# A change to a kernel

A Trainium2 kernel in raw Bass. Each change is traced through the code before it is run; then its result is given, and at the end why.

## The inputs

From the reference program:

~~~python
D_MODEL = 1024
BATCH = 1
SEQ = 512
DEPTH = 2
D_MIX = D_MODEL
GROUP = D_MIX // 4
HEAD_DIM = 64
N_HEADS = GROUP // HEAD_DIM
D_IN = 10 * GROUP
CONV_WIDTH = 31
RET_CHUNK = 128
RET_ROT_THETA = 10000.0
MOBA_BLOCK = 256
MOBA_TOPK = 3
MOBA_QCHUNK = 64
ROPE_THETA = 500000.0
ROT_DIM = HEAD_DIM // 4
POOL_WINDOWS = (2, 4, 8, 16)
POOL_GROUP = GROUP // len(POOL_WINDOWS)
D_FF = -(-8 * D_MODEL // (3 * 256)) * 256
NEG = -1e30
kernel_name = "hybrid_parallel_conv_ret_moba_pool"
_drawn_inputs = setup_inputs
def setup_inputs(seed: int = 0) -> dict:
    key = jax.random.key(seed)
    ks = jax.random.split(key, 24)
    f32 = jnp.float32
    nrm = lambda k, shp, sc: jax.random.normal(k, shp, f32) * sc
    L = DEPTH
    return {
        "x": nrm(ks[0], (BATCH, SEQ, D_MODEL), 1.0),
        "attn_pre_g": 1.0 + nrm(ks[1], (L, D_MODEL), 0.05),
        "w_in": nrm(ks[2], (L, D_MODEL, D_IN), D_MODEL ** -0.5),
        "conv_w": nrm(ks[3], (L, CONV_WIDTH, GROUP), CONV_WIDTH ** -0.5),
        "conv_b": nrm(ks[4], (L, GROUP), 0.02),
        "conv_ln_g": 1.0 + nrm(ks[5], (L, GROUP), 0.05),
        "conv_ln_b": nrm(ks[6], (L, GROUP), 0.02),
        "ret_gn_g": 1.0 + nrm(ks[7], (L, GROUP), 0.05),
        "ret_gn_b": nrm(ks[8], (L, GROUP), 0.02),
        "pool_w": nrm(ks[9], (L, len(POOL_WINDOWS), POOL_GROUP, POOL_GROUP), POOL_GROUP ** -0.5),
        "pool_b": nrm(ks[10], (L, GROUP), 0.02),
        "pool_scale": 1.0 + nrm(ks[11], (L, GROUP), 0.1),
        "w_out": nrm(ks[12], (L, D_MIX, D_MODEL), D_MIX ** -0.5),
        "attn_post_g": 1.0 + nrm(ks[13], (L, D_MODEL), 0.05),
        "ffn_pre_g": 1.0 + nrm(ks[14], (L, D_MODEL), 0.05),
        "w_gate": nrm(ks[15], (L, D_MODEL, D_FF), D_MODEL ** -0.5),
        "w_up": nrm(ks[16], (L, D_MODEL, D_FF), D_MODEL ** -0.5),
        "w_down": nrm(ks[17], (L, D_FF, D_MODEL), D_FF ** -0.5),
        "ffn_post_g": 1.0 + nrm(ks[18], (L, D_MODEL), 0.05),
    }
def setup_inputs(seed=0):
    import zlib
    import numpy as np
    out = dict(_drawn_inputs(seed))
    spreads = {}
    factors = {'conv_ln_b': 4.734, 'ret_gn_b': 5.349, 'pool_b': 2.938}
    for name, (base, spread) in spreads.items():
        noise = np.random.default_rng([zlib.crc32(name.encode()), seed]).standard_normal(out[name].shape)
        drawn = base * np.exp(spread * noise) if base else spread * noise
        out[name] = __import__('jax').numpy.asarray(drawn.astype(out[name].dtype))
    for name, factor in factors.items():
        out[name] = (out[name] * factor).astype(out[name].dtype)
    return out
~~~

## The kernel

This version passes the check below. Parts that the changes do not touch are left out, as marked.

~~~python
import math
from contextlib import ExitStack
import concourse.bass as bass
from concourse import mybir
F32 = mybir.dt.float32
F16 = mybir.dt.float16
BF16 = mybir.dt.bfloat16
I32 = mybir.dt.int32
ALU = mybir.AluOpType
ACT = mybir.ActivationFunctionType
AX_X = mybir.AxisListType.X
P = 128
DM = 1024
S = 512
L = 2
KT = DM // P
HALF = S // 2
NT = S // P
G = DM // 4
HD = 64
NH = G // HD
CW = 31
FF = 2816
FT = FF // P
WINDOWS = (2, 4, 8, 16)
SLOT = 2048
PARTS = 4
RAW = SLOT // PARTS
NRAW = 4
RING = 8
W_SCALE = 1024.0
A_SCALE = 32.0
UNSCALE = 1.0 / (W_SCALE * A_SCALE)
RSQRT_MAGIC = float(0x5F3759DF)
RS = -8192.0
RN = -1024.0 / 27.0
CONV_A, CONV_G, MQ, MK, MV, RQ, RK, RV, POOL, RG = range(10)
# ... lines 38 to 40 left out
N_IN, N_OUT, N_GU, N_DN = 10, 4, FT, FT // 2
# ... lines 42 to 44 left out
SLOTS = DN0 + N_DN
GU_HEAD = 4
DN_TAIL = 4
HALVES = ((0, 1), (2, 3))
TILES = (0, 1, 2, 3)
# ... lines 50 to 64 left out
PAIR = (0, 2, 6, 4)
# ... lines 66 to 68 left out
for slot, tiles in UNITS:
# ... lines 70 to 89 left out
AT = [dict(AT0) for _ in range(L)]
PAR = {}
PAR_COLS = 0
for name, cols in (("cw", 2 * CW), ("cb", 2),
                   ("lng", 2), ("lnb", 2), ("gng", 2), ("gnb", 2), ("pb", 2), ("ps", 2)):
# ... lines 95 to 100 left out
for name, _, cols, _ in PARX_FROM:
    PARX[name] = PARX_COLS
    PARX_COLS += cols
CST = {}
CST_COLS = 0
for name, cols in (("ident", P), ("tri", P), ("ident16", P // 2),
                   ("neg16", P // 2), ("rqc", NT * NH * 32), ("rqs", NT * NH * 32),
                   ("rkc", NT * NH * 32), ("rks", NT * NH * 32), ("mc", NT * NH * 8), ("ms", NT * NH * 8),
                   ("adj", 2 * 16)):
    CST[name] = CST_COLS
    CST_COLS += cols
def trunk_program(nc, x, weights, params, gains, pool_w, consts, out):
    with ExitStack() as ctx:
        def sb(name, shape, dt=F32):
            return ctx.enter_context(nc.sbuf_tensor(name, shape, dt))
        def sem(name):
            return ctx.enter_context(nc.semaphore(name))
        xs = sb("xs", [P, NT, DM])
# ... lines 119 to 121 left out
        gbc = sb("gbc", [P, 2, DM])
        sink = sb("sink", [P, DM], BF16)
        gt = sb("gt", [P, 2, HALF])[:, :, :]
        raw = sb("raw", [P, NRAW, RAW])
        ring = sb("ring", [P, RING, 2, SLOT], F16)
        U = sb("U", [P, FT * S])
# ... lines 128 to 133 left out
        ps = ctx.enter_context(nc.psum_tensor("ps", [P, 8 * 512], F32))
        bank = [ps[:, 512 * i:512 * (i + 1)] for i in range(8)]
        def C(name):
            at = CST[name]
# ... lines 138 to 141 left out
        fT = U[:, :].bitcast(F16).rearrange("p (h f t) -> p h f t", h=2, f=FT)
        def carve(buf, sizes):
            at, got = 0, []
# ... lines 145 to 150 left out
        ycat = ycat_w.bitcast(F16).rearrange("p (h k t) -> p h k t", h=2, k=KT)
        ubuf = ubuf_w.rearrange("p (c t) -> p c t", c=2)
# ... lines 153 to 178 left out
        state = state_w.rearrange("p (c e) -> p c e", c=2)
# ... lines 180 to 183 left out
        (rsx, rst, rsy, nmr, nms, sums, rinv, bst, mvr, cst_st, cmv, ssq, nv, ny, nh) = carve(
            small, [10, 10, 10, 10, 8, 8, 8, 48, 16, 12, 4, 8, 8, 8, 4])
# ... lines 186 to 189 left out
        def tok(t):
            return slice(P * t, P * (t + 1))
# ... lines 192 to 202 left out
        gain_in = [sem(f"gain_in{b}") for b in range(2)]
        consts_in = sem("consts_in")
        params_in = sem("params_in")
        maps_in = sem("maps_in")
        x_in = [sem(f"x_in{t}") for t in range(NT)]
        hi_split = sem("hi_split")
        lo_split = sem("lo_split")
        unit_done = sem("unit_done")
        mqT_sb = sem("mqT_sb")
        dve_tick = sem("dve_tick")
        setup_done = sem("setup_done")
        y_sq = sem("y_sq")
        x_upd = sem("x_upd")
# ... lines 216 to 269 left out
        mY_ps = sem("mY_ps")
        moba_hi = sem("moba_hi")
        moba_y = sem("moba_y")
        sil_done = sem("sil_done")
# ... lines 274 to 279 stand in the diff
            return l * NU + UNIT_AT[(slot, 2 * s + 1)] + 1
        def tile_no(l, slot, t):
            return l * NU + UNIT_AT[(slot, t)] + 1
        def slot_free(n):
            return l_of(n) * NU + LAST_OF[n % SLOTS] + 1
        def l_of(n):
            return n // SLOTS
        def hs(l, s):
            return 2 * l + s + 1
        def ts(l, t):
            return NT * l + t + 1
        def ths(l, t, h):
            return NH * (NT * l + t) + h + 1
# ... lines 293 to 302 left out
        def yno(kind, l, t):
            return NT * (2 * l + (kind == "fpost")) + t
# ... lines 305 to 310 left out
        def _(sp):
            def gain_load(g, l):
                sp.dma_start(gbc[:, g % 2, :], gains[l, g, :, :]).then_inc(gain_in[g % 2], 16)
            for t in range(2):
                sp.dma_start(xs[:, t, :], x[tok(t), :]).then_inc(x_in[t], 16)
            gain_load(1, 0)
            sp.dma_start(ident, consts[:, 0:P]).then_inc(ident_in, 16)
            for n in range(PARTS * L * SLOTS):
                l, at = n // (PARTS * SLOTS), n % (PARTS * SLOTS)
                if n == PARTS:
                    sp.dma_start(par[:, :, :], params).then_inc(params_in, 16)
                if n >= NRAW:
                    sp.wait_ge(lo_split, n - NRAW + 1)
                sp.dma_start(raw[:, n % NRAW, :], weights[n, :, :]).then_inc(
                    raw_in[n % NRAW], 16)
                if n == 2 * PARTS - 1:
                    for t in range(2, NT):
                        sp.dma_start(xs[:, t, :], x[tok(t), :]).then_inc(x_in[t], 16)
                if n == 3 * PARTS - 1:
                    sp.dma_start(cst[:, P:], consts[:, P:]).then_inc(consts_in, 16)
                    sp.wait_ge(dve_tick, 1)
                    for i in range(L):
                        for g in range(4):
                            r = slice(HD * (g % 2), HD * (g % 2) + HD)
                            sp.dma_start(bd[r, i, g // 2, r], pool_w[i, g, :, :]).then_inc(maps_in, 16)
                if at == PARTS * (GU0 + 3) - 1:
                    sp.wait_ge(mPT_ps, ths(l, NT - 1, NH - 1))
                    gain_load(0, l)
                    sp.wait_ge(mPV, ths(l, NT - 1, NH - 1))
                    gain_load(3, l)
                if at == PARTS * (GU0 + 20) - 1:
                    sp.wait_ge(x_upd, yno("post", l, NT - 1) + 1)
                    gain_load(2, l)
# ... lines 344 to 353 stand in the diff
            pool.wait_ge(params_in, 16)
            for l in range(L):
                for name, source, cols, scale in PARX_FROM:
                    nc.gpsimd.tensor_scalar(parx[:, l, PARX[name]:PARX[name] + cols],
                                            par[:, l, PAR[source]:PAR[source] + cols], scale, 1.0, ALU.mult,
                                            ALU.mult).then_inc(setup_done, 1)
            for l in range(L):
                cw = par[:, l, PAR["cw"]:PAR["cw"] + 2 * CW]
                nc.gpsimd.tensor_scalar(cw, cw, 0.5 * UNSCALE, 1.0, ALU.mult, ALU.mult).then_inc(setup_done, 1)
            pool.wait_ge(setup_done, SCALED)
            for l in range(L):
                pbs = parx[:, l, PARX["pbs"]:PARX["pbs"] + 2]
                nc.gpsimd.tensor_tensor(pbs, pbs, par[:, l, PAR["ps"]:PAR["ps"] + 2],
                                        ALU.mult).then_inc(setup_done, 1)
        @block.tensor
        def _(pe):
            mm = nc.tensor.matmul
            freed_by = [None] * 8
            def take(b, sem, value):
                if freed_by[b] is not None:
                    pe.wait_ge(*freed_by[b])
                freed_by[b] = (sem, value)
            def split3(dst, w, a, first, last, weights_still, **kw):
                for i, (pw, pa) in enumerate(((0, 0), (0, 1), (1, 0))):
                    st, mv_ = (w[pw], a[pa]) if weights_still else (a[pa], w[pw])
                    ins = mm(dst, st, mv_, start=first and i == 0, stop=last and i == 2, **kw)
                return ins
            def transpose(dst, src):
                return nc.tensor.transpose(dst, src, ident)
            def last_read(l, slot, s):
                if slot >= GU0:
                    return f_sb, fno(l, slot - GU0, 2 * s)
                return {CONV_A: (hb_sb, hs(l, s)), CONV_G: (glu_th, hs(l, s)), RQ: (rot_done, 2 * hs(l, s) - 1),
                        RK: (rot_done, 2 * hs(l, s)), RV: (rv_sb, hs(l, s)), POOL: (pool_u, hs(l, s)),
                        MQ: (mq_sb, hs(l, s)), MK: (mk_sb, hs(l, s)), MV: (mv_sb, hs(l, s)),
                        RG: (ret_g, hs(l, s))}[slot]
            def unit(l, i, between):
                slot, tiles = UNITS[i]
                s, t = tiles[0] // 2, tiles[0]
                if FIRST_OF[slot] == i:
                    pe.wait_ge(lo_split, PARTS * (l * SLOTS + slot + 1))
                wide = slot < OUT0 or GU0 <= slot < DN0
                w = [ring[:, (l * SLOTS + slot) % RING, p, :].rearrange(
                    "p (k n) -> p k n", k=KT if wide else 2) for p in range(2)]
                pre = {0: "pre", GU0: "fpre"}.get(slot)
                if pre:
                    pe.wait_ge(h_lo, xno(pre, l, tiles[-1]) + 1)
                if slot < OUT0:
                    b = unit_bank(slot, s)
                    take(b, *last_read(l, slot, s))
                    for c in range(2):
                        for k in range(KT):
                            between(KT * c + k)
                            if slot in TOKEN_MAJOR:
                                cols, rows = slice(0, G), tok(2 * s + c)
                            else:
                                cols, rows = slice(P * c, P * (c + 1)), half(s)
                            last = split3(b256(b)[:, c, :], [w[0][:, k, cols], w[1][:, k, cols]],
                                          [hT[:, 0, k, rows], hT[:, 1, k, rows]],
                                          k == 0, k == KT - 1, slot not in TOKEN_MAJOR)
                elif wide:
                    f = slot - GU0
                    dst = gu_tiles(f, tiles)
                    for b in ([unit_bank(slot, s)] if len(tiles) == 2 else [2 * (f % 2), 2 * (f % 2) + 1]):
                        take(b, *last_read(l, slot, s))
                    for c in range(2):
                        for k in range(KT):
                            between(KT * c + k)
                            cols = slice(P * c, P * (c + 1))
                            last = split3(dst[c], [w[0][:, k, cols], w[1][:, k, cols]],
                                          [hT[:, 0, k, span(tiles)], hT[:, 1, k, span(tiles)]],
                                          k == 0, k == KT - 1, True)
                else:
                    kind, n = ("post", slot - OUT0) if slot < GU0 else ("fpost", slot - DN0)
                    if kind == "post" and t % 2 == 0:
                        pe.wait_ge((moba_y, conv_y, ret_y, pool_y)[n], hs(l, s))
# ... lines 430 to 446 stand in the diff
                pe.wait_ge(xn_sb, n + 1)
                for b in (PAIR[t], PAIR[t] + 1):
                    take(b, h_lo, n + 1)
                for k in range(KT):
                    last = transpose(b128(PAIR[t] + k // 4)[:, k % 4, :], xn[t % 2][:, P * k:P * (k + 1)])
                last.then_inc(hT_ps, 1)
            def rows_of(h):
                return slice(HD * (h % 2), HD * (h % 2) + HD)
            def ret_T(l, t):
                pe.wait_ge(rot_done, 2 * hs(l, t // 2))
                take(4, retT_sb, ts(l, t))
                for q in range(2):
                    for c in range(2):
                        last = transpose(b128(4)[:, 2 * q + c, :], qk[:, q, t % 2, P * c:P * (c + 1)])
                last.then_inc(retT_ps, 1)
            def ret_S(l, t):
# ... lines 463 to 465 left out
                for h in range(NH):
                    r = rows_of(h)
                    last = mm(b128((6, 4)[h % 2])[:, h // 2, :], rT[r, 2 + h // 2, :], rT[r, h // 2, :],
                              start=True, stop=True)
                last.then_inc(retS_ps, 1)
            def ret_O(l, t):
                pe.wait_ge(retS_sb, 2 * ts(l, t))
                pe.wait_ge(rv_sb, hs(l, t // 2))
                if t:
                    pe.wait_ge(state_sb, (NT - 1) * l + t)
                take(5, retO_sb, ts(l, t))
                o = bank[5][:, 0:NH * HD].rearrange("p (h e) -> p h e", h=NH)
                for c in range(2):
                    for h in (2 * c, 2 * c + 1):
                        last = mm(o[:, h, :], sm[:, h, :], rv[:, t, HD * h:HD * (h + 1)], start=h == 0,
                                  stop=t == 0 and h == NH - 1, skip_group_check=True)
                    if t:
                        last = mm(bank[5][:, P * c:P * (c + 1)], rT[:, c, :], state[:, c, :], start=False,
                                  stop=c == 1, skip_group_check=True)
                if t < NT - 1:
                    take(6, state_sb, (NT - 1) * l + t + 1)
                    for c in range(2):
                        pc = slice(P * c, P * (c + 1))
                        last = mm(b128(6)[:, c, :], qk[:, 1, t % 2, pc], rv[:, t, pc], start=True, stop=True)
                last.then_inc(retO_ps, 1)
            def to_channels(b, src, done):
                for c in range(2):
                    for t in range(2):
                        last = transpose(b256(b)[:, c, tok(t)], src[:, t, P * c:P * (c + 1)])
                last.then_inc(done, 1)
# ... lines 496 to 499 left out
            def conv_T(l, s):
                pe.wait_ge(conv_sb, hs(l, s))
                take(5, convN_sb, 2 * hs(l, s))
                for t in range(2):
                    for c in range(2):
                        last = transpose(b256(5)[:, t, P * c:P * (c + 1)], cacc[:, c, tok(t)])
                last.then_inc(convT_ps, 1)
# ... lines 507 to 510 left out
            def pool_Y(l, s):
                pe.wait_ge(pool_sb, hs(l, s))
                pe.wait_ge(maps_in, 16 * 4 * L)
                take(6, pool_y32, 2 * hs(l, s))
                for c in range(2):
                    last = mm(b256(6)[:, c, :], bd[:, l, c, :], pooled[:, c, :], start=True, stop=True)
                last.then_inc(poolY_ps, 1)
            def moba_T(l, t):
                pe.wait_ge(mrot, hs(l, t // 2))
                take(4, mkT_sb, ts(l, t))
                for q in range(2):
                    for c in range(2):
                        last = transpose(b128(4)[:, 2 * q + c, :], mqk[:, q, t % 2, P * c:P * (c + 1)])
                last.then_inc(mT_ps, 1)
            def moba_S(l, t, h0):
                if h0 == 0:
                    pe.wait_ge(consts_in, 16)
# ... lines 528 to 537 left out
            def moba_PT(l, t, h):
                pe.wait_ge(mP, ths(l, t, h))
                take(5, mPT_sb, ths(l, t, h))
                for j in range(t + 1):
                    last = transpose(b128(5)[:, j, :], pr[:, h % 2, tok(j)])
                last.then_inc(mPT_ps, 1)
            def moba_O(l, t, h):
# ... lines 545 to 548 left out
                for j in range(t + 1):
                    last = mm(bank[7][:, HD * h:HD * (h + 1)], pT[:, h % 2, j, :],
                              mv[:, j, HD * h:HD * (h + 1)], start=j == 0, stop=j == t)
                last.then_inc(mPV, 1)
# ... lines 553 to 556 left out
            def moba_stage(l, s, k):
# ... lines 558 to 563 left out
                if k >= 2:
                    moba_O(l, *th_of(k - 2, 0))
                    moba_O(l, *th_of(k - 2, 1))
                if 1 <= k <= 4:
# ... lines 568 to 574 stand in the diff
                        if at == AT[l]["ret_T", t]: ret_T(l, t)
                        if at == AT[l]["ret_S", t]: ret_S(l, t)
                        if at == AT[l]["ret_O", t]: ret_O(l, t)
                    if at == AT[l]["ret_Y", s]: ret_Y(l, s)
                    if at == AT[l]["conv_T", s]: conv_T(l, s)
                    if at == AT[l]["conv_Y", s]: conv_Y(l, s)
                    if at == AT[l]["pool_Y", s]: pool_Y(l, s)
                    for i in range(2):
                        if at == AT[l]["moba_T", 2 * s + i]: moba_T(l, 2 * s + i)
                    for k in range(6):
                        if at == AT[l]["moba_stage", 6 * s + k]: moba_stage(l, s, k)
                    if at == AT[l]["moba_Y", s]: moba_Y(l, s)
                for t in TILES:
                    if at == AT[l]["fpre_T", t]: h_T("fpre", l, t)
                if l + 1 < L:
# ... lines 590 to 596 stand in the diff
                    unit(l, i, lambda part: small_products(l, TICK0[i] + part))
        @block.scalar
        def _(act):
            A = nc.scalar.activation
# ... lines 601 to 606 stand in the diff
                    act.wait_ge(y_sq, n)
# ... lines 608 to 613 stand in the diff
                    act.wait_ge(x_upd, yno(*(("post", l) if kind == "fpre" else ("fpost", l - 1)), t) + 1)
# ... lines 615 to 620 stand in the diff
            def hi_of(src, ready, kt, l, s, scale, done):
                act.wait_ge(ready, hs(l, s) * (2 if ready is pool_y32 else 1))
                copy(ycat[:, 0, kt:kt + 2, half(s)], src, scale).then_inc(done, 1)
            th_read, ybuf_read = [], []
# ... lines 625 to 632 left out
            def glu_tanh(l, s):
                act.wait_ge(unit_done, unit_no(l, CONV_G, s))
                th_free((hb_sb, hs(l, s)))
                A(th, b256(unit_bank(CONV_G, s)), ACT.Tanh, scale=0.5 * UNSCALE).then_inc(glu_th, 1)
            def rg_tanh(l, s):
                act.wait_ge(unit_done, unit_no(l, RG, s))
                th_free((ret_g, hs(l, s)))
                A(th, b256(unit_bank(RG, s)), ACT.Tanh, scale=0.5 * UNSCALE).then_inc(rg_th, 1)
# ... lines 641 to 675 left out
            def from_unit(l, slot, s, dst, done):
                act.wait_ge(unit_done, unit_no(l, slot, s))
                copy(dst, b256(unit_bank(slot, s)), UNSCALE).then_inc(done, 1)
# ... lines 679 to 683 left out
            def ret_O_copy(l, t):
# ... lines 685 to 687 left out
                copy(osb[:, t % 2, :], bank[5][:, 0:G]).then_inc(retO_sb, 1)
            def moba_in(l, s, q):
                slot, done = ((MQ, mq_sb), (MK, mk_sb))[q]
                act.wait_ge(unit_done, unit_no(l, slot, s))
                if l or s:
                    act.wait_ge(mT_ps, ts(l, 2 * s) - 1)
                copy(mqk[:, q, :, :], b256(unit_bank(slot, s)),
                     UNSCALE * (HD ** -0.5 if q == 0 else 1.0)).then_inc(done, 1)
            def m_T_copy(l, t):
# ... lines 697 to 699 left out
                if l:
                    act.wait_ge(mS_ps, ths(l - 1, NT - 1, NH - 1))
                copy(mqT[:, t % 2, :, :], b128(4)[:, 0:2, :]).then_inc(mqT_sb, 1)
                copy(mkT[:, :, tok(t)], b128(4)[:, 2:4, :]).then_inc(mkT_sb, 1)
            def m_exp(l, t, h):
# ... lines 705 to 712 left out
                A(pr[:, h % 2, 0:w], bank[(4, 6)[h % 2]][:, 0:w], ACT.Exp, bias=nms[:, c:c + 1],
                  accum_out=sums[:, c:c + 1]).then_inc(mP, 1)
# ... lines 715 to 730 left out
            def silu(l, f, tiles):
                n = fno(l, f, tiles[0])
                act.wait_ge(unit_done, tile_no(l, GU0 + f, tiles[0]))
                if n > 2:
                    act.wait_ge(f_sb, n - 2)
                A(sil[:, n % 2, 0:P * len(tiles)], gu_tiles(f, tiles)[0], ACT.Silu,
                  scale=UNSCALE).then_inc(sil_done, 1)
            def hidden_hi(l, f, tiles):
                n = fno(l, f, tiles[0])
                act.wait_ge(f_sb, n)
                copy(fT[:, 0, f, span(tiles)], fbuf[:, n % 2, 0:P * len(tiles)]).then_inc(f_hi, 1)
            def hidden_steps(l, i0, i1):
                for i in range(i0, i1):
# ... lines 744 to 747 left out
                    if 3 in tiles:
                        split_hi(l * SLOTS + GU0 + f + RING)
            def split_hi(*slots):
                for n in slots:
                    if n >= L * SLOTS:
                        continue
                    if n >= RING:
                        act.wait_ge(unit_done, slot_free(n - RING))
                    for part in range(PARTS):
                        i = PARTS * n + part
                        act.wait_ge(raw_in[i % NRAW], 16 * (i // NRAW + 1))
                        copy(ring[:, n % RING, 0, raw_part(part)], raw[:, i % NRAW, :], W_SCALE).then_inc(hi_split, 1)
            square_x("pre", 0, 0)
            square_x("pre", 0, 1)
# ... lines 762 to 787 stand in the diff
                moba_in(l, 0, 1)
                split_hi(z + 7)
                m_T_copy(l, 0)
                m_T_copy(l, 1)
                glu_tanh(l, 1)
                m_stage(l, 0, 0)
                split_hi(z + 8)
                m_stage(l, 0, 1)
                split_hi(z + 9)
                moba_in(l, 1, 0)
                split_hi(z + 10)
                moba_in(l, 1, 1)
                split_hi(z + 11)
# ... lines 801 to 849 left out
                split_hi(z + 17)
                square_y("post", l, 0)
                square_x("fpre", l, 0)
                square_y("post", l, 1)
                h_hi_of("fpre", l, 0)
                square_x("fpre", l, 1)
                square_y("post", l, 2)
                h_hi_of("fpre", l, 1)
                square_x("fpre", l, 2)
                split_hi(z + 18)
                square_y("post", l, 3)
                split_hi(z + 19)
                h_hi_of("fpre", l, 2)
                square_x("fpre", l, 3)
                hidden_steps(l, 0, 1)
                split_hi(z + 20)
                h_hi_of("fpre", l, 3)
                split_hi(z + 21)
# ... lines 868 to 883 stand in the diff
            ticks = [0]
            def tick(ins):
                ins.then_inc(dve_tick, 1)
                ticks[0] += 1
                return ticks[0]
            def after(n=None):
                dve.wait_ge(dve_tick, ticks[0] if n is None else n)
            def rsqrt(cols, fill=None):
                xx, tt, yy = rsx[:, cols], rst[:, cols], rsy[:, cols]
                after()
                tick(V.tensor_scalar(yy.bitcast(I32), xx.bitcast(I32), -0.5, RSQRT_MAGIC, ALU.mult, ALU.add))
                for step, c in enumerate((-3.0, -12.0, -768.0)):
# ... lines 896 to 898 left out
                    after(n)
                    if cols.stop - cols.start == 2:
                        for i in (cols.start, cols.start + 1):
                            n = tick(V.tensor_scalar(rst[:, i:i + 1], rsy[:, i:i + 1], rsy[:, i:i + 1],
                                                     rsx[:, i:i + 1], ALU.mult, ALU.mult))
                    else:
# ... lines 905 to 907 left out
                        after(n)
                        n = tick(V.tensor_tensor(tt, tt, xx, ALU.mult))
                    if fill:
                        fill()
                    after(n)
                    ins = V.scalar_tensor_tensor(out=yy, in0=tt, scalar=c, in1=yy, op0=ALU.add, op1=ALU.mult)
                    if step < 2:
                        tick(ins)
                return ins
            def split_lo(*slots):
                for slot in slots:
                    if slot >= L * SLOTS:
                        continue
                    for part in range(PARTS):
                        n = PARTS * slot + part
                        dve.wait_ge(hi_split, n + 1)
# ... lines 924 to 933 stand in the diff
                tick(V.tensor_scalar(h, y, y, v, ALU.mult, ALU.mult))
                after()
                tick(V.scalar_tensor_tensor(out=h, in0=h, scalar=-10.0 / 3.0, in1=h, op0=ALU.add, op1=ALU.mult))
                after()
                tick(V.scalar_tensor_tensor(out=y, in0=h, scalar=5.0, in1=y, op0=ALU.add, op1=ALU.mult))
                after()
                tick(V.tensor_scalar(h, y, y, v, ALU.mult, ALU.mult))
                after()
                tick(V.scalar_tensor_tensor(out=y, in0=h, scalar=-64.0 / 3.0, in1=y, op0=ALU.add, op1=ALU.mult))
# ... lines 943 to 948 stand in the diff
                    dve.wait_ge(gain_in[0], 16 * (2 * l + (1 if kind == "post" else 2)))
                tick(V.scalar_tensor_tensor(out=pair(t), in0=pair(t), scalar=r, in1=gbc[:, 0, :], op0=ALU.mult,
                                            op1=ALU.mult))
# ... lines 952 to 958 stand in the diff
                    dve.wait_ge(gain_in[1], 16 * (2 * l + (1 if kind == "pre" else 2)))
                if n > 1:
                    dve.wait_ge(hT_ps, n - 1)
                if kind == "fpre" and t == 1:
                    dve.wait_ge(convT_ps, hs(l, 1))
                    dve.wait_ge(mY_ps, hs(l, 1))
# ... lines 965 to 970 stand in the diff
                                       op1=ALU.subtract).then_inc(h_lo, 1)
            def lo_of(src, ready, kt, l, s, scale, done):
                dve.wait_ge(ready, hs(l, s))
                V.scalar_tensor_tensor(out=ycat[:, 1, kt:kt + 2, half(s)], in0=src, scalar=scale,
                                       in1=ycat[:, 0, kt:kt + 2, half(s)], op0=ALU.mult,
                                       op1=ALU.subtract).then_inc(done, 1)
            def glu(l, s):
                dve.wait_ge(unit_done, unit_no(l, CONV_A, s))
                dve.wait_ge(glu_th, hs(l, s))
                at = CW - 1 + HALF * s
                V.scalar_tensor_tensor(out=hbuf[:, :, at:at + HALF], in0=th, scalar=1.0,
                                       in1=b256(unit_bank(CONV_A, s)), op0=ALU.add,
                                       op1=ALU.mult).then_inc(hb_sb, 1)
            tap_tick = [0, 0]
            taps_done = {}
            def conv(l, s, n):
                if (l, s) not in taps_done:
# ... lines 988 to 991 left out
                    if s == 0:
                        dve.wait_ge(hT_ps, xno("pre", l, NT - 1) + 1)
                for i in range(taps_done[(l, s)], min(taps_done[(l, s)] + n, 2 * CW)):
                    k, c = i // 2, i % 2
                    src = hbuf[:, c, HALF * s + k:HALF * s + k + HALF]
# ... lines 997 to 999 left out
                    else:
                        after(tap_tick[c])
                        ins = V.scalar_tensor_tensor(out=cacc[:, c, :], in0=src, scalar=w,
# ... lines 1003 to 1035 left out
            def rotate(out_, u, cos, sin, n, w):
# ... lines 1037 to 1043 left out
                tick(V.tensor_tensor(mb[:, :, 1, :], u[:, :, 0, :], sin, ALU.mult))
                after()
                return V.tensor_tensor(out_, ma, mb, ALU.add)
# ... lines 1047 to 1049 left out
            def ret_rotate(l, s, q):
                slot = (RQ, RK)[q]
                dve.wait_ge(unit_done, unit_no(l, slot, s))
                if l or s:
                    dve.wait_ge(retO_ps, ts(l, 2 * s) - 1)
                u = bank[unit_bank(slot, s)][:, :].rearrange("p (a h d) -> p a h d", h=2, d=32)
                dst = qk[:, q, :, :].rearrange("p t (a h d) -> p (t a) h d", h=2, d=32)
                rotate(dst, u, table(("rqc", "rkc")[q], s, 32), table(("rqs", "rks")[q], s, 32), 2 * NH,
                       32).then_inc(rot_done, 1)
                scratch_read[:] = [(rot_done, 2 * hs(l, s) - 1 + q)]
            def moba_rotate(l, s):
                dve.wait_ge(mq_sb, hs(l, s))
# ... lines 1062 to 1067 stand in the diff
                    ins = rotate(u, u, table("mc", s, 8), table("ms", s, 8), 2 * NH, 8)
                    if q == 0:
                        scratch_read[:] = [(dve_tick, tick(ins))]
                    else:
# ... lines 1072 to 1081 left out
            def ret_state(l, t):
                dve.wait_ge(retO_ps, ts(l, t))
                if t == 0:
                    after(zeroed[0])
                else:
                    dve.wait_ge(state_sb, (NT - 1) * l + t)
                for i in range(2):
                    r = slice(HD * i, HD * i + HD)
                    ins = V.tensor_tensor(state[r, :, r], state[r, :, r], b128(6)[r, 0:2, r], ALU.add)
# ... lines 1091 to 1123 left out
            def pool_windows(l, s):
# ... lines 1125 to 1129 left out
                at = 16 + HALF * s
# ... lines 1131 to 1147 left out
                for i, (r, c, v) in enumerate(sums_):
                    ins = V.scalar_tensor_tensor(out=pooled[r, c, :], in0=v, scalar=1.0 / WINDOWS[i],
# ... lines 1150 to 1174 left out
            def hidden(l, f, tiles):
# ... lines 1176 to 1179 left out
                V.scalar_tensor_tensor(out=fbuf[:, n % 2, 0:w], in0=gu_tiles(f, tiles)[1],
                                       scalar=UNSCALE * A_SCALE, in1=sil[:, n % 2, 0:w], op0=ALU.mult,
                                       op1=ALU.mult).then_inc(f_sb, 1)
            def hidden_lo(l, f, tiles):
                n, w = fno(l, f, tiles[0]), P * len(tiles)
                dve.wait_ge(f_hi, n)
                V.tensor_tensor(fT[:, 1, f, span(tiles)], fbuf[:, n % 2, 0:w], fT[:, 0, f, span(tiles)],
                                ALU.subtract).then_inc(f_lo, 1)
            def hidden_steps(l, i0, i1):
                for i in range(i0, i1):
                    f, tiles = HIDDEN[i]
                    hidden(l, f, tiles)
                    if i:
                        hidden_lo(l, *HIDDEN[i - 1])
# ... lines 1194 to 1199 stand in the diff
            norm_x("pre", 0, 1)
# ... lines 1201 to 1232 stand in the diff
                moba_rotate(l, 0)
                split_lo(z + 7)
                conv(l, 0, 8)
                m_max(l, 0, 0)
                m_max(l, 0, 1)
                split_lo(z + 8)
                glu(l, 1)
# ... lines 1240 to 1242 left out
                split_lo(z + 9)
                conv(l, 0, 10)
                split_lo(z + 10)
                conv(l, 0, 8)
                moba_rotate(l, 1)
                split_lo(z + 11)
# ... lines 1249 to 1309 left out
                split_lo(z + 17)
                norm_y("post", l, 0)
                norm_x("fpre", l, 0)
                norm_y("post", l, 1)
                h_lo_of("fpre", l, 0)
                norm_x("fpre", l, 1)
                norm_y("post", l, 2)
                h_lo_of("fpre", l, 1)
                norm_x("fpre", l, 2)
                split_lo(z + 18)
                norm_y("post", l, 3)
                split_lo(z + 19)
                h_lo_of("fpre", l, 2)
                norm_x("fpre", l, 3)
                hidden_steps(l, 0, 1)
                split_lo(z + 20)
                h_lo_of("fpre", l, 3)
                split_lo(z + 21)
# ... lines 1328 to 1344 stand in the diff
    return np.cos(ang), np.sin(ang)
def constants():
    import numpy as np
# ... lines 1348 to 1384 left out
    for slot, blk in BLOCK_OF.items():
# ... lines 1386 to 1412 left out
~~~

## The check

Each version is built for the chip and then run in the instruction-level simulator with its race detector on. The run must end, and the outputs must be finite and agree with the reference within bounds. A version can fail by a data race, a semaphore race, a deadlock, NaN or inf, wrong values, a read of memory that it has not written, or a refusal by the build. The simulator fills memory that was never written with NaN and refuses most reads of bytes that still belong to an earlier tile.

## Change 1, to the kernel above

~~~diff
--- before.py
+++ after.py
@@ -274,6 +274,8 @@
         f_sb = sem("f_sb")
         f_hi = sem("f_hi")
         f_lo = sem("f_lo")
+        dn_half = sem("dn_half")
+        out_ready = sem("out_ready")
         stored = sem("stored")
         raw_in = [sem(f"raw_in{i}") for i in range(NRAW)]
         def unit_no(l, slot, s):
@@ -344,10 +346,11 @@
                     if l + 1 < L:
                         sp.wait_ge(xn_sb, xno("fpre", l, NT - 1) + 1)
                         gain_load(1, l + 1)
-            for t in range(NT):
-                sp.wait_ge(x_upd, yno("fpost", L - 1, t) + 1)
-                sp.dma_start(out[tok(t), :], xs[:, t, :]).then_inc(stored, 16)
-            sp.wait_ge(stored, 16 * NT)
+            for i in range(2 * NT):
+                t, cols = i // 2, slice(512 * (i % 2), 512 * (i % 2 + 1))
+                sp.wait_ge(out_ready, i + 1)
+                sp.dma_start(out[tok(t), cols], xs[:, t, cols]).then_inc(stored, 16)
+            sp.wait_ge(stored, 32 * NT)
         SCALED = L * (len(PARX_FROM) + 1)
         @block.gpsimd
         def _(pool):
@@ -430,17 +433,19 @@
                     if n == 0:
                         for b in (PAIR[t], PAIR[t] + 1):
                             take(b, x_upd, yno(kind, l, t) + 1)
-                    for c in range(2):
+                    src = ycat if kind == "post" else fT
+                    final = (l, slot, t) == (L - 1, SLOTS - 1, NT - 1)
+                    for i, (m, c) in enumerate([(i // 2, i % 2) if final else (i % 2, i // 2) for i in range(4)]):
                         k = (4, 0, 2, 6)[n] + c if kind == "post" else 2 * n + c
-                        src = ycat if kind == "post" else fT
+                        between(i)
                         if kind == "fpost" and t in (0, 2):
                             pe.wait_ge(f_lo, fno(l, k, t))
-                        for m in range(2):
-                            between(2 * c + m)
-                            cols = slice(512 * m, 512 * (m + 1))
-                            last = split3(bank[PAIR[t] + m][:, :], [w[0][:, c, cols], w[1][:, c, cols]],
-                                          [src[:, 0, k, tok(t)], src[:, 1, k, tok(t)]], n == 0 and c == 0,
-                                          c == 1 and n == (N_OUT if kind == "post" else N_DN) - 1, False)
+                        cols = slice(512 * m, 512 * (m + 1))
+                        last = split3(bank[PAIR[t] + m][:, :], [w[0][:, c, cols], w[1][:, c, cols]],
+                                      [src[:, 0, k, tok(t)], src[:, 1, k, tok(t)]], n == 0 and c == 0,
+                                      c == 1 and n == (N_OUT if kind == "post" else N_DN) - 1, False)
+                        if final and i == 1:
+                            last.then_inc(dn_half, 1)
                 last.then_inc(unit_done, 1)
             def h_T(kind, l, t):
                 n = xno(kind, l, t)
@@ -568,7 +573,7 @@
                     moba_PT(l, *th_of(k - 1, 1))
             def small_products(l, at):
                 for t in (2, 3):
-                    if l and at == AT[l]["pre_T", t]: h_T("pre", l, t)
+                    if at == AT[l]["pre_T", t]: h_T("pre", l, t)
                 for s in range(2):
                     for i in range(2):
                         t = 2 * s + i
@@ -590,7 +595,7 @@
                     for t in (0, 1):
                         if at == AT[l]["pre_T", t]: h_T("pre", l + 1, t)
             pe.wait_ge(ident_in, 16)
-            for t in TILES:
+            for t in (0, 1):
                 h_T("pre", 0, t)
             for l in range(L):
                 for i in range(NU):
@@ -601,6 +606,8 @@
             def copy(dst, src, scale=1.0):
                 return A(dst, src, ACT.Copy, scale=scale)
             def square_y(kind, l, t):
+                if l < 0:
+                    return
                 n = yno(kind, l, t)
                 act.wait_ge(unit_done, tile_no(l, OUT0 + N_OUT - 1 if kind == "post" else SLOTS - 1, t))
                 if n:
@@ -608,6 +615,8 @@
                 A(sink[:, :], pair(t), ACT.Square, scale=UNSCALE * DM ** -0.5,
                   accum_out=ssq[:, t:t + 1]).then_inc(y_sq, 1)
             def square_x(kind, l, t):
+                if l == L:
+                    return
                 if kind == "pre" and l == 0:
                     act.wait_ge(x_in[t], 16)
                 else:
@@ -615,6 +624,8 @@
                 A(pair(t), xs[:, t, :], ACT.Square, scale=DM ** -0.5,
                   accum_out=ssq[:, 4 + t:5 + t]).then_inc(x_sq, 1)
             def h_hi_of(kind, l, t):
+                if l == L:
+                    return
                 act.wait_ge(hT_ps, xno(kind, l, t) + 1)
                 copy(hT[:, 0, :, tok(t)], pair(t).rearrange("p (k t) -> p k t", k=KT),
                      A_SCALE / RN).then_inc(h_hi, 1)
@@ -762,26 +773,18 @@
             split_hi(0)
             h_hi_of("pre", 0, 0)
             h_hi_of("pre", 0, 1)
-            split_hi(1)
-            square_x("pre", 0, 2)
-            square_x("pre", 0, 3)
+            split_hi(1, 2)
             act.wait_ge(setup_done, SCALED + L)
-            split_hi(2)
-            h_hi_of("pre", 0, 2)
-            h_hi_of("pre", 0, 3)
             split_hi(3)
             for l in range(L):
                 z = l * SLOTS
-                if l:
-                    square_y("fpost", l - 1, 3)
-                    h_hi_of("pre", l, 2)
-                    square_x("pre", l, 3)
-                    glu_tanh(l, 0)
-                    split_hi(z + 4)
-                    h_hi_of("pre", l, 3)
-                else:
-                    glu_tanh(l, 0)
-                    split_hi(4)
+                square_x("pre", l, 2)
+                square_y("fpost", l - 1, 3)
+                h_hi_of("pre", l, 2)
+                square_x("pre", l, 3)
+                glu_tanh(l, 0)
+                split_hi(z + 4)
+                h_hi_of("pre", l, 3)
                 split_hi(z + 5)
                 moba_in(l, 0, 0)
                 split_hi(z + 6)
@@ -868,16 +871,23 @@
                 hidden_steps(l, 1, len(HIDDEN))
                 hidden_hi(l, *HIDDEN[-1])
                 split_hi(*(z + DN0 + c + RING for c in range(N_DN - DN_TAIL)))
-                last_layer = l == L - 1
-                for t in range(3):
-                    square_y("fpost", l, t)
-                    if not last_layer:
-                        if t:
-                            h_hi_of("pre", l + 1, t - 1)
-                        square_x("pre", l + 1, t)
-                if not last_layer:
-                    split_hi(*(z + SLOTS + c for c in range(RING - DN_TAIL, 4)))
-            square_y("fpost", L - 1, 3)
+                square_y("fpost", l, 0)
+                square_x("pre", l + 1, 0)
+                square_y("fpost", l, 1)
+                h_hi_of("pre", l + 1, 0)
+                square_x("pre", l + 1, 1)
+                square_y("fpost", l, 2)
+                h_hi_of("pre", l + 1, 1)
+                split_hi(z + SLOTS)
+                split_hi(z + SLOTS + 1)
+                split_hi(z + SLOTS + 2)
+                split_hi(z + SLOTS + 3)
+            for m in range(2):
+                act.wait_ge(*((dn_half, 1) if m == 0 else (unit_done, tile_no(L - 1, SLOTS - 1, NT - 1))))
+                if m == 0:
+                    act.wait_ge(y_sq, yno("fpost", L - 1, NT - 1))
+                A(sink[:, 512 * m:512 * (m + 1)], bank[PAIR[NT - 1] + m][:, :], ACT.Square, scale=UNSCALE * DM ** -0.5,
+                  accum_out=ssq[:, NT - 1 + 4 * m:NT + 4 * m]).then_inc(y_sq, 1)
         @block.vector
         def _(dve):
             V = nc.vector
@@ -924,10 +934,13 @@
                         V.scalar_tensor_tensor(out=ring[:, slot % RING, 1, raw_part(part)], in0=raw[:, n % NRAW, :],
                                                scalar=W_SCALE, in1=ring[:, slot % RING, 0, raw_part(part)],
                                                op0=ALU.mult, op1=ALU.subtract).then_inc(lo_split, 1)
-            def rstd(c, mean_done):
+            def rstd(c, mean_done, other=None):
                 v, y, h = nv[:, c:c + 1], ny[:, c:c + 1], nh[:, c % 4:c % 4 + 1]
                 dve.wait_ge(*mean_done)
-                tick(V.tensor_scalar(v, ssq[:, c:c + 1], 1e-6, None, ALU.add))
+                if other is None:
+                    tick(V.tensor_scalar(v, ssq[:, c:c + 1], 1e-6, None, ALU.add))
+                else:
+                    tick(V.tensor_scalar(v, ssq[:, c:c + 1], ssq[:, other:other + 1], 1e-6, ALU.add, ALU.add))
                 after()
                 tick(V.tensor_scalar(y.bitcast(I32), v.bitcast(I32), -0.5, RSQRT_MAGIC, ALU.mult, ALU.add))
                 after()
@@ -943,6 +956,11 @@
                 after()
                 return y
             def norm_y(kind, l, t):
+                if l < 0:
+                    return
+                if (kind, l) == ("fpost", L - 1):
+                    norm_out(t)
+                    return
                 n = yno(kind, l, t)
                 r = rstd(t, (y_sq, n + 1))
                 if t == 0:
@@ -952,7 +970,23 @@
                 after()
                 V.scalar_tensor_tensor(out=xs[:, t, :], in0=pair(t), scalar=UNSCALE / RN, in1=xs[:, t, :],
                                        op0=ALU.mult, op1=ALU.add).then_inc(x_upd, 1)
+            def norm_out(t):
+                n = yno("fpost", L - 1, t)
+                final = t == NT - 1
+                r = rstd(t, (y_sq, n + 1 + final), 4 + t if final else None)
+                if t == 0:
+                    dve.wait_ge(gain_in[0], 16 * 2 * L)
+                for m in range(2):
+                    cols = slice(512 * m, 512 * (m + 1))
+                    src = bank[PAIR[t] + m][:, :]
+                    at = tick(V.scalar_tensor_tensor(out=src, in0=src, scalar=r, in1=gbc[:, 0, cols], op0=ALU.mult,
+                                                     op1=ALU.mult))
+                    after(at)
+                    V.scalar_tensor_tensor(out=xs[:, t, cols], in0=src, scalar=UNSCALE / RN, in1=xs[:, t, cols],
+                                           op0=ALU.mult, op1=ALU.add).then_inc(out_ready, 1)
             def norm_x(kind, l, t):
+                if l == L:
+                    return
                 n = xno(kind, l, t)
                 r = rstd(4 + t, (x_sq, n + 1))
                 if t == 0:
@@ -965,6 +999,8 @@
                 V.scalar_tensor_tensor(out=xn[t % 2], in0=xs[:, t, :], scalar=r, in1=gbc[:, 1, :], op0=ALU.mult,
                                        op1=ALU.mult).then_inc(xn_sb, 1)
             def h_lo_of(kind, l, t):
+                if l == L:
+                    return
                 dve.wait_ge(h_hi, xno(kind, l, t) + 1)
                 V.scalar_tensor_tensor(out=hT[:, 1, :, tok(t)], in0=pair(t).rearrange("p (k t) -> p k t", k=KT),
                                        scalar=A_SCALE / RN, in1=hT[:, 0, :, tok(t)], op0=ALU.mult,
@@ -1062,6 +1098,7 @@
                 dve.wait_ge(mk_sb, hs(l, s))
                 if s == 0:
                     dve.wait_ge(hT_ps, xno("pre", l, NT - 2) + 1)
+                    dve.wait_ge(consts_in, 16)
                 for q in range(2):
                     u = mqk[:, q, :, :].rearrange("p t (a d) -> p (t a) d", d=HD)[:, :, 0:16].rearrange(
                         "p a (h d) -> p a h d", h=2)
@@ -1194,6 +1231,10 @@
                     if 3 in tiles:
                         split_lo(l * SLOTS + GU0 + f + RING)
             zeroed = [0]
+            def zero(l):
+                dve.wait_ge(unit_done, unit_no(l, CONV_A, 0))
+                tick(V.memset(state, 0.0))
+                zeroed[0] = tick(V.memset(ubuf[:, :, 0:16], 0.0))
             tick(V.memset(bd[:, :, :, :], 0.0))
             tick(V.memset(hbuf[:, :, 0:CW - 1], 0.0))
             norm_x("pre", 0, 0)
@@ -1201,32 +1242,20 @@
             split_lo(0)
             h_lo_of("pre", 0, 0)
             h_lo_of("pre", 0, 1)
-            split_lo(1)
-            norm_x("pre", 0, 2)
-            norm_x("pre", 0, 3)
-            split_lo(2)
-            h_lo_of("pre", 0, 2)
-            h_lo_of("pre", 0, 3)
+            split_lo(1, 2)
+            dve.wait_ge(setup_done, SCALED + L)
             split_lo(3)
-            dve.wait_ge(setup_done, SCALED + L)
             for l in range(L):
                 z = l * SLOTS
-                if l:
-                    norm_x("pre", l, 2)
-                    norm_y("fpost", l - 1, 3)
-                    h_lo_of("pre", l, 2)
-                    norm_x("pre", l, 3)
-                    glu(l, 0)
-                    split_lo(z + 4)
-                    h_lo_of("pre", l, 3)
-                else:
-                    glu(l, 0)
-                    split_lo(4)
-                    dve.wait_ge(consts_in, 16)
+                norm_x("pre", l, 2)
+                norm_y("fpost", l - 1, 3)
+                h_lo_of("pre", l, 2)
+                norm_x("pre", l, 3)
+                glu(l, 0)
+                split_lo(z + 4)
+                h_lo_of("pre", l, 3)
                 split_lo(z + 5)
-                dve.wait_ge(unit_done, unit_no(l, CONV_A, 0))
-                tick(V.memset(state, 0.0))
-                zeroed[0] = tick(V.memset(ubuf[:, :, 0:16], 0.0))
+                zero(l)
                 conv(l, 0, 6)
                 split_lo(z + 6)
                 conv(l, 0, 6)
@@ -1328,17 +1357,18 @@
                 hidden_steps(l, 1, len(HIDDEN))
                 hidden_lo(l, *HIDDEN[-1])
                 split_lo(*(z + DN0 + c + RING for c in range(N_DN - DN_TAIL)))
-                last_layer = l == L - 1
-                for t in range(3):
-                    norm_y("fpost", l, t)
-                    if not last_layer:
-                        if t:
-                            h_lo_of("pre", l + 1, t - 1)
-                        if t < 2:
-                            norm_x("pre", l + 1, t)
-                if not last_layer:
-                    split_lo(*(z + SLOTS + c for c in range(RING - DN_TAIL, 4)))
-            norm_y("fpost", L - 1, 3)
+                norm_y("fpost", l, 0)
+                norm_x("pre", l + 1, 0)
+                norm_y("fpost", l, 1)
+                h_lo_of("pre", l + 1, 0)
+                norm_x("pre", l + 1, 1)
+                norm_y("fpost", l, 2)
+                h_lo_of("pre", l + 1, 1)
+                split_lo(z + SLOTS)
+                split_lo(z + SLOTS + 1)
+                split_lo(z + SLOTS + 2)
+                split_lo(z + SLOTS + 3)
+            norm_out(NT - 1)
 def rotary_table(dim, theta, np):
     inv = 1.0 / (theta ** (np.arange(0, dim, 2, dtype=np.float32) / np.float32(dim)))
     ang = (np.arange(S, dtype=np.float32)[:, None] * inv[None, :].astype(np.float32)).astype(np.float32)
~~~

### Trace

1. The diff, in order.
- New semaphores `dn_half` and `out_ready`.
- SP: the output is stored as eight half-rows gated by `out_ready`; `stored` target is 32*NT.
- PE OUT/DN branch: flattened loop, reordered for the final tile only, with a `dn_half` increment.
- PE: `h_T("pre", 0, 2)` and `(…, 3)` move into `small_products`; the prologue keeps t = 0, 1.
- ACT: guards for l < 0 and l == L. The layer start is unified and `square_x("pre", l, 2)` moves there. The layer end now splits `z + SLOTS` to `z + SLOTS + 3`, and the last square is halved into ssq columns 3 and 7.
- DVE: `rstd` takes a second sum, `norm_out` is new, the `consts_in` wait moves to `moba_rotate`, `zero(l)` is new, and the layer start and end mirror ACT.

2. PE final unit. For (1, SLOTS-1, 3) the pairs (m, c) are (0,0), (0,1), (1,0), (1,1). PAIR[3] = 4, so bank 4 is complete after i = 1, where `last.then_inc(dn_half, 1)` sits on the matmul itself. ACT then reads bank 4 while PE writes bank 5. These are different banks, which the Trainium skill's PSUM page allows. For other tiles (i % 2, i // 2) gives m fastest within c, which is the old order. `between(i)` runs before the `f_lo` wait instead of after it; the products it issues carry their own waits. This closes.

3. Final square and `norm_out(3)`. n = yno("fpost", 1, 3) = 4*3+3 = 15. ACT waits y_sq >= 15, then adds two, giving 17. DVE waits n + 1 + final = 17 and reads ssq columns 3 and 4 + 3 = 7. ACT writes column 3 for m = 0 and column 7 for m = 1. Column 7 was last used by `square_x("fpre", 1, 3)`, consumed long before. `tensor_scalar` with a [P,1] pointer scalar and an immediate is legal. DVE writes banks 4 and 5 only after both squares. This closes.

4. Output stores. `out_ready` rises once per half, t = 0..3 and m = 0, 1, by DVE alone: 8 increments. SP waits 1..8 and stores half i. `stored` reaches 8*16 = 128 = 32*4. `norm_out(0)` waits gain_in[0] >= 16*2*2 = 64, equal to 16*(2*1 + 2) of the old path. Correct.

5. Layer 0 start. Does any engine wait on something behind it? DVE does `split_lo(3)`, then `norm_x("pre", 0, 2)` (x_sq >= 3, hT_ps >= 1), and `h_lo_of` waits h_hi. ACT does `square_x` of tile 2 after `split_hi(3)`, then waits hT_ps >= 3. PE reaches that transpose at its `pre_T` tick, with slots 0 to 3 already split. Layer 1 of the passing code has slots 0 to 3 split and the same ticks, because both entries of AT copy AT0. The exact ticks are left out. The x tiles 2 and 3 are loaded at n = 7, and the consts wait is now in `moba_rotate(l, 0)` before `table("mc", …)`. No cycle is seen in printed lines.

6. Layer end, the ring splits. The new lines are `split_hi(z + SLOTS)` through `+ 3`. The removed line was `split_hi(*(z + SLOTS + c for c in range(RING - DN_TAIL, 4)))`. With RING = 8 and DN_TAIL = 4 that is range(4, 4), which is empty. So who split these four slots before?

7. The kept line is `split_hi(*(z + DN0 + c + RING for c in range(N_DN - DN_TAIL)))`. FT = 2816/128 = 22 and N_DN = 11, so c = 0..6, covering z + DN0 + 8 to z + DN0 + 14. `SLOTS = DN0 + N_DN` gives DN0 = SLOTS - 11, so the range is z + SLOTS - 3 to z + SLOTS + 3. The last four are exactly the slots now added. Cross-check: taking 10 input slots and 4 output slots, GU0 = 14, DN0 = 36, SLOTS = 47. The hidden steps split 22..43, the kept line 44..50, and the next layer starts at z + 4 = 51. The old sequence has no gap and no repetition. The new one does 47, 48, 49, 50 twice, on ACT and on DVE.

8. Does a guard skip the second pass? `if n >= L * SLOTS: continue` has 94, so for l = 0 nothing is skipped. For l = 1 the slots are 94 to 97 and are skipped. The fault occurs once, between the layers.

9. Second pass, first part: n = 47, i = 188. ACT waits raw_in[0] >= 16*48, met by the first pass. It reads raw[:, 0]. SP's load of n = 204 targets the same raw[:, 0] (204 % 4 = 0) and waits only lo_split >= 201, which is met once part 200, the first of slot 50, has been split on DVE in the first pass. Its completion would raise raw_in[0] to 16*52. ACT waits for no such value, and SP does not wait for this second read. The write of part 204 and the read of the repeated part 188 are therefore unordered.

10. The ring side. The second `copy` writes ring[:, 47 % 8 = 7, 0]. PE's unit for layer 1 slot 0 waits lo_split >= 4*48 = 192, met by the first pass, and h_lo for its tiles. DVE performs `h_lo_of("pre", 1, 1)` before its repeated splits, so if that first unit covers tiles 0 and 1, as the passing layer start with tile 2 transposed later implies, PE may read ring slot 7 while ACT rewrites it. `slot_free(39)` concerns only the previous occupant. DVE's second `split_lo(47)` waits hi_split >= 189, already met, so it reads ring hi and raw with no order against ACT's rewriting either.

11. Consequences. lo_split gets 16 surplus increments, so every later `sp.wait_ge(lo_split, n - NRAW + 1)` passes 16 parts early and loads overwrite raw before it is split. Weights would also be wrong. Surplus increments starve nobody, so a hang is not the first expectation. Mixed increments on raw_in are possible but come later than the access in step 9.

12. Weighing. The final-half path, output stores and layer 0 start hold as printed. The repeated splitting of slots 47 to 50 is certain on every schedule, and its first effect is unordered access to `raw` and `ring` by DMA, ACT, DVE and PE. The race detector should report this before the values are compared; wrong values are the alternative. The forecast is a data race.

Verdict before the run: it fails with a data race (chance of passing: 3 in 100).

### Result

The version failed with a data race.

~~~text
RaceCondition: Single-core race (core 0)
READ(raw) without proper synchronization with prior op WRITE(raw) that updates raw_in0 to 832, but this READ only waited on raw_in0 >= 816. The prior op is SDMA packets on HWDGE queue of SP (qSPDynamicHW) engines 0,1,2,3,4,5,6,7,8,9,10,11,12,13,14,15 (#224 on engine 0).
Prior Instruction I-482 :  SP DMACopy wait:S[lo_split]>=201 out=[dt.float32@raw_set:[[2048, 128], [1, 512]]] in=[dt.float32@weights_dram_set+13369344:[[512, 128], [1, 512]]] queue=qSPDynamicHW mode=Copy oob_is_err=True cce_op=AluOpType.bypass single_packet=False ant_dge_precooked=True  update:S[raw_in0]+=16
Current Instruction I-8980 : ACT Activation wait:S[raw_in0]>=768 out=[dt.float16@ring_set+28672:[[32768, 128], [1, 512]]] in=[dt.float32@raw_set:[[2048, 128], [1, 512]], 0, 1024, 0] func=ActivationFunctionType.Copy  update:S[hi_split]++1
~~~

## Trying a fix

Steps 7 and 9 found this: I-8980 is the repeated part 188 (`raw_in0` >= 768), I-482 the load of part 204 (832); 816 is ACT's earlier wait for part 200. Each slot must be split once, so the eight added calls go and the kept range stays.

~~~diff
--- before.py
+++ after.py
@@ -879,8 +879,4 @@
                 square_y("fpost", l, 2)
                 h_hi_of("pre", l + 1, 1)
-                split_hi(z + SLOTS)
-                split_hi(z + SLOTS + 1)
-                split_hi(z + SLOTS + 2)
-                split_hi(z + SLOTS + 3)
             for m in range(2):
                 act.wait_ge(*((dn_half, 1) if m == 0 else (unit_done, tile_no(L - 1, SLOTS - 1, NT - 1))))
@@ -1365,8 +1361,4 @@
                 norm_y("fpost", l, 2)
                 h_lo_of("pre", l + 1, 1)
-                split_lo(z + SLOTS)
-                split_lo(z + SLOTS + 1)
-                split_lo(z + SLOTS + 2)
-                split_lo(z + SLOTS + 3)
             norm_out(NT - 1)
 def rotary_table(dim, theta, np):
~~~

ACT and DVE again split slots 47 to 50 once, in the kept range, and the next call is `z + 4` = 51, so `hi_split` and `lo_split` match SP's part numbers. No wait counts on the removed increments. The remaining risk is a second fault in the layer 0 start, whose ticks and banks are partly left out, or in the final halves; the printed waits there close, so a pass is likely. Chance of passing: 88 in 100.

The patched version passed the check.

The pass confirms that the eight repeated calls were the fault and that nothing else in the change fails this check: the layer 0 start, the halved last square and the half-row stores ran in it, though no run tests them apart. The patched version was not run on a chip. The patch cures the fault and adds no wait. It gives up only the repeated splits, and the printed lines show no third place to mend.

## Why change 1 failed

The rule comes from the code: SP reuses a raw buffer after one `split_lo` of its part, since `sp.wait_ge(lo_split, n - NRAW + 1)` counts one increment per part, so every read of a part must be ordered before the increment that frees its buffer, and that increment must come only once. A second pass over a part already handed back breaks both. Before the change the line over `range(RING - DN_TAIL, 4)` was empty, and that kept the pass single. The fault would be there on a chip too: the first pass has already split part 200 from the same buffer, so the repeated read of part 188 finds part 200 or a later one there, possibly part 204 as it lands, and `lo_split` runs 16 ahead.

The trace in hindsight. The forecast was right. Steps 6 to 9 decided it, and they hold. Step 7 took GU0 = 14 from left-out lines, but its main count needs only `SLOTS = DN0 + N_DN`, and the message confirms slot 47. Step 10's overlap with PE rests on the left-out `UNITS`, and the message reports no such access. Step 5 left the tick positions open; the patched version ran to the end with that layer 0 start, so no deadlock stands there in the simulator. The surplus `lo_split` counts of step 11 are gone from the patched version, since both repeated passes are removed.

To carry over. When a change adds or rewrites calls that fill a ring for the next layer, list the slot numbers every kept loop already covers, and check that no part is read after its buffer is handed back and that each part adds only the increments that the waits count.
